# Tail of the kernel: the last residual tile computed in two column halves, with its row statistics and the final store rebalanced

A Trainium2 kernel in raw Bass, reviewed for correctness before it was run.

## The reference

~~~python
import jax, jax.numpy as jnp
from jax import lax
import numpy as np
D_MODEL = 2048
BATCH = 1
SEQ = 512
DEPTH = 1
HEAD_DIM = 64
N_HEADS_A = 16
N_HEADS_B = 16
N_KV_B = 2
REP_B = N_HEADS_B // N_KV_B
D_A = N_HEADS_A * HEAD_DIM
D_B = N_HEADS_B * HEAD_DIM
D_KV_B = N_KV_B * HEAD_DIM
D_MIX = D_A + D_B
IN_COLS = 3 * D_A + D_B + 2 * D_KV_B
N_ALIBI = N_HEADS_A + N_HEADS_B
DILATED_CFG = ((128, 1), (512, 4), (2048, 16))
SWA_WINDOW = 128
BLK = 128
D_FF = -(-(8 * D_MODEL) // (3 * 256)) * 256
EPS = 1e-6
kernel_name = "hybrid_dilated_swa_sink_alibi"
def rmsnorm(x, g):
    xf = x.astype(jnp.float32)
    y = xf * lax.rsqrt(jnp.mean(xf * xf, axis=-1, keepdims=True) + EPS)
    return (y * g.astype(jnp.float32)).astype(x.dtype)
def alibi_slopes():
    idx = jnp.arange(N_ALIBI, dtype=jnp.float32)
    s = jnp.exp2(-8.0 * (idx + 1.0) / N_ALIBI)
    return s[0::2], s[1::2]
def banded_parts(q, k, v, slopes, max_dist, pos_scale):
    n, g, r, L, dh = q.shape
    nb = -(-L // BLK)
    pad = nb * BLK - L
    q = jnp.pad(q, ((0, 0), (0, 0), (0, 0), (0, pad), (0, 0)))
    k = jnp.pad(k, ((0, 0), (0, 0), (BLK, pad), (0, 0)))
    v = jnp.pad(v, ((0, 0), (0, 0), (BLK, pad), (0, 0)))
    qb = q.reshape(n, g, r, nb, BLK, dh)
    kb = k.reshape(n, g, nb + 1, BLK, dh)
    vb = v.reshape(n, g, nb + 1, BLK, dh)
    kw = jnp.concatenate([kb[:, :, :-1], kb[:, :, 1:]], axis=3)
    vw = jnp.concatenate([vb[:, :, :-1], vb[:, :, 1:]], axis=3)
    scores = jnp.einsum('ngrbqd,ngbkd->ngrbqk', qb, kw).astype(jnp.float32) * (dh ** -0.5)
    qi = jnp.arange(BLK)[:, None]
    ki = jnp.arange(2 * BLK)[None, :]
    dist = qi + BLK - ki
    key_pos = jnp.arange(nb)[:, None, None] * BLK + ki[None] - BLK
    valid = (dist >= 0) & (dist <= max_dist) & (key_pos >= 0)
    bias = -slopes.astype(jnp.float32)[:, :, None, None, None] * (dist * pos_scale).astype(jnp.float32)
    logits = jnp.where(valid, scores + bias, -jnp.inf)
    m = jnp.max(logits, axis=-1, keepdims=True)
    p = jnp.exp(logits - m)
    s = jnp.sum(p, axis=-1, keepdims=True)
    num = jnp.einsum('ngrbqk,ngbkd->ngrbqd', p, vw.astype(jnp.float32))
    num = num.reshape(n, g, r, nb * BLK, dh)[:, :, :, :L]
    m = m.reshape(n, g, r, nb * BLK, 1)[:, :, :, :L]
    s = s.reshape(n, g, r, nb * BLK, 1)[:, :, :, :L]
    return num, m, s
def dilated_attention(q, k, v, slopes):
    b, h, s_len, dh = q.shape
    nums, ms, ss = [], [], []
    for window, d in DILATED_CFG:
        ls = s_len // d
        def to_sub(t):
            return t.reshape(b, h, ls, d, dh).transpose(3, 0, 1, 2, 4).reshape(d * b, h, ls, dh)
        def from_sub(t):
            c = t.shape[-1]
            return t[:, :, 0].reshape(d, b, h, ls, c).transpose(1, 2, 3, 0, 4).reshape(b, h, s_len, c)
        num, m, sm = banded_parts(to_sub(q)[:, :, None], to_sub(k), to_sub(v),
                                  slopes[:, None], window // d, d)
        nums.append(from_sub(num))
        ms.append(from_sub(m))
        ss.append(from_sub(sm))
    m_all = jnp.maximum(jnp.maximum(ms[0], ms[1]), ms[2])
    w = [jnp.exp(mi - m_all) for mi in ms]
    numer = nums[0] * w[0] + nums[1] * w[1] + nums[2] * w[2]
    denom = ss[0] * w[0] + ss[1] * w[1] + ss[2] * w[2]
    return numer / denom
def swa_sink_attention(q, k, v, slopes, sinks):
    num, m, s = banded_parts(q, k, v, slopes, SWA_WINDOW - 1, 1)
    sink = sinks.astype(jnp.float32)[None, :, :, None, None]
    m2 = jnp.maximum(m, sink)
    c = jnp.exp(m - m2)
    return (num * c) / (s * c + jnp.exp(sink - m2))
def setup_inputs(seed: int = 0) -> dict:
    key = jax.random.key(seed)
    ks = jax.random.split(key, 12)
    f32 = jnp.float32
    x = jax.random.normal(ks[0], (BATCH, SEQ, D_MODEL), f32)
    attn_norm = 1.0 + 0.05 * jax.random.normal(ks[1], (DEPTH, D_MODEL), f32)
    w_in = jax.random.normal(ks[2], (DEPTH, D_MODEL, IN_COLS), f32) * D_MODEL ** -0.5
    sinks = 0.5 * jax.random.normal(ks[3], (DEPTH, N_HEADS_B), f32)
    out_norm_a = 1.0 + 0.05 * jax.random.normal(ks[4], (DEPTH, D_A), f32)
    out_norm_b = 1.0 + 0.05 * jax.random.normal(ks[5], (DEPTH, D_B), f32)
    w_out = jax.random.normal(ks[6], (DEPTH, D_MIX, D_MODEL), f32) * D_MIX ** -0.5
    ffn_norm = 1.0 + 0.05 * jax.random.normal(ks[7], (DEPTH, D_MODEL), f32)
    w_gate = jax.random.normal(ks[8], (DEPTH, D_MODEL, D_FF), f32) * D_MODEL ** -0.5
    w_up = jax.random.normal(ks[9], (DEPTH, D_MODEL, D_FF), f32) * D_MODEL ** -0.5
    w_down = jax.random.normal(ks[10], (DEPTH, D_FF, D_MODEL), f32) * D_FF ** -0.5
    final_norm = 1.0 + 0.05 * jax.random.normal(ks[11], (D_MODEL,), f32)
    return {"x": x, "attn_norm": attn_norm, "w_in": w_in, "sinks": sinks,
            "out_norm_a": out_norm_a, "out_norm_b": out_norm_b, "w_out": w_out,
            "ffn_norm": ffn_norm, "w_gate": w_gate, "w_up": w_up, "w_down": w_down,
            "final_norm": final_norm}
def reference(x, attn_norm, w_in, sinks, out_norm_a, out_norm_b, w_out,
              ffn_norm, w_gate, w_up, w_down, final_norm):
    b, s_len, _ = x.shape
    slopes_a, slopes_b = alibi_slopes()
    slopes_b = slopes_b.reshape(N_KV_B, REP_B)
    for l in range(DEPTH):
        h = rmsnorm(x, attn_norm[l])
        proj = jnp.einsum('bsd,de->bse', h, w_in[l])
        c0, c1, c2 = D_A, 2 * D_A, 3 * D_A
        c3, c4 = c2 + D_B, c2 + D_B + D_KV_B
        qa = proj[..., :c0].reshape(b, s_len, N_HEADS_A, HEAD_DIM).transpose(0, 2, 1, 3)
        ka = proj[..., c0:c1].reshape(b, s_len, N_HEADS_A, HEAD_DIM).transpose(0, 2, 1, 3)
        va = proj[..., c1:c2].reshape(b, s_len, N_HEADS_A, HEAD_DIM).transpose(0, 2, 1, 3)
        qb = proj[..., c2:c3].reshape(b, s_len, N_KV_B, REP_B, HEAD_DIM).transpose(0, 2, 3, 1, 4)
        kb = proj[..., c3:c4].reshape(b, s_len, N_KV_B, HEAD_DIM).transpose(0, 2, 1, 3)
        vb = proj[..., c4:].reshape(b, s_len, N_KV_B, HEAD_DIM).transpose(0, 2, 1, 3)
        out_a = dilated_attention(qa, ka, va, slopes_a)
        out_a = out_a.transpose(0, 2, 1, 3).reshape(b, s_len, D_A).astype(x.dtype)
        out_b = swa_sink_attention(qb, kb, vb, slopes_b, sinks[l].reshape(N_KV_B, REP_B))
        out_b = out_b.transpose(0, 3, 1, 2, 4).reshape(b, s_len, D_B).astype(x.dtype)
        mix = jnp.concatenate([rmsnorm(out_a, out_norm_a[l]),
                               rmsnorm(out_b, out_norm_b[l])], axis=-1)
        x = x + jnp.einsum('bse,ed->bsd', mix, w_out[l])
        h = rmsnorm(x, ffn_norm[l])
        gate = jnp.einsum('bsd,df->bsf', h, w_gate[l])
        up = jnp.einsum('bsd,df->bsf', h, w_up[l])
        x = x + jnp.einsum('bsf,fd->bsd', jax.nn.silu(gate) * up, w_down[l])
    return rmsnorm(x, final_norm)
_drawn_inputs = setup_inputs
def setup_inputs(seed=0):
    import zlib
    import numpy as np
    out = dict(_drawn_inputs(seed))
    spreads = {}
    factors = {}
    for name, (base, spread) in spreads.items():
        noise = np.random.default_rng([zlib.crc32(name.encode()), seed]).standard_normal(out[name].shape)
        drawn = base * np.exp(spread * noise) if base else spread * noise
        out[name] = __import__('jax').numpy.asarray(drawn.astype(out[name].dtype))
    for name, factor in factors.items():
        out[name] = (out[name] * factor).astype(out[name].dtype)
    return out
~~~

## The kernel before

This version passed the check below.

Parts that the change does not touch are left out, as marked.

~~~python
import numpy as np
import concourse.bass as bass
from concourse import mybir
from concourse.alu_op_type import AluOpType as ALU
ACT = mybir.ActivationFunctionType
AX_X = mybir.AxisListType.X
F32 = mybir.dt.float32
F32R = mybir.dt.float32r
BYTES = 4
P = 128
SEQ = 512
D = 2048
DH = 64
HEADS = 16
D_A = HEADS * DH
D_KV = 2 * DH
IN_COLS = 2 * D_A + D_A + 2 * D_KV
FF = 5632
EPS = 1e-6
NT = SEQ // P
KD = D // P
NC = D // SEQ
PAIRS = HEADS // 2
RING = 4
AHEAD = RING - 1
UNIT = 512
WINDOW = 128
BIG = 1.0e30
FLOOR = 3.0e38
U_KVB = 0
U_FIRST = 8
U_PAIR = 20
PAIR_U = 12
U_OUT = U_PAIR + PAIR_U * (PAIRS - 1)
U_DOWN = U_OUT + 64
TILES = FF // P
CHUNK = 8
CHUNKS = (TILES - 4) // CHUNK
U_LAST = U_DOWN + 4 * CHUNK + 2 * CHUNK * (CHUNKS - 1)
G_MIX = 8
G_DOWN = G_MIX + NC
TAKEN_MIX = 4 * G_DOWN
TAKEN_CHUNK = TAKEN_MIX + 16
TAKEN_DOWN = TAKEN_CHUNK + 8 * (CHUNKS - 1)
DOUBLES = KD // 4
QUAD = 7
HALF = SEQ // 2
RING_T = 3
ALL_T = DOUBLES * TILES
FIRST = [(0, 0), (0, 1), (0, 2), (1, 0), (1, 1), (1, 2), (0, 3), (1, 3)]
MIX_PLACE = (1, 3, 2, 0)
LOOP_G = 6
BANK_Q, BANK_K, BANK_QB = 6, 4, 1
BANK_S = (2, 3)
BANK_PT, BANK_O = 5, 7
BANK_SQ = (5, 2)
BANK_G = (0, 4, 6, 1)
BANK_X = (2, 3, 5, 7)
BANK_SET = (BANK_G, BANK_X)
X_PARTS = ((0, 1), (1, 2), (2, 3), (3, 4), (4, 5), (5, 6), (6, 8), (8, 10), (10, 12), (12, 14), (14, 16))
X_ORDER = ("x0", "w0", "x1", "x2", "x3", "w1", "x4", "x5", "w2", "x6", "w3", "x7", "x8", "w4", "x9", "w5", "x10", "w6", "w7")
HEAD_START = (("h", 0), ("w", 0), ("h", 1), ("h", 2), ("h", 3), ("w", 1), ("h", 4), ("h", 5), ("w", 2), ("h", 6), ("h", 7),
              ("w", 3), ("h", 8), ("h", 9), ("w", 4), ("h", 10), ("h", 11), ("w", 5), ("h", 12), ("h", 13), ("w", 6), ("h", 14),
              ("h", 15), ("w", 7), ("f", 0), ("f", 1), ("f", 2), ("s", 0), ("s", 1))
CB_KB, CB_VB = 3 * PAIRS, 3 * PAIRS + 1
BANK_KB, BANK_VB = 2, 3
V1, V5, V6, V7, V3, V2, V4 = range(7)
V_UNITS = 28
V_BANK = ((0, 4), (5, 7), (2, 3), (0, 4), (2, 3), (5, 7), (0, 4))
BANK_Q0, BANK_K0, BANK_QB0, BANK_TURN = 1, 6, 1, 1
EARLY = tuple(("S", j) for j in range(4)) + sum(((("P", i), ("S", 4 + i)) for i in range(12)), ()) + tuple(("S", j) for j in range(16, 28))
WARM = 12
FIRST_SQ = NT
X_LOADED, X_SPILLED, X_BACK = 16, 32, 48
LAST = [(t, n) for n in range(NC) for t in (0, 1)] + [(t, n) for t in (2, 3) for n in range(NC)]
LAST_BANK = (0, 4, 6, 1, 2, 3, 5, 7)
FAST = 7
FAST_U = 2 * FAST
FAST_SUMS = 8
FAST_FROM = "xxyzyxz"
FAST_BANK = ((0, 4), (6, 1))
P5, P6, P7, P3, P1, P4, P2 = range(FAST)
SLOTS = (("S", 0), ("S", 1), ("P", 0), ("S", 2), ("P", 1), ("S", 3), ("P", 2), ("S", 4), ("P", 3), ("S", 5),
         ("P", 4), ("S", 6), ("P", 5), ("S", 7), ("P", 6), ("S", 8), ("P", 7), ("S", 9), ("S", 10), ("P", 8),
         ("S", 11), ("P", 9), ("S", 12), ("P", 10), ("S", 13), ("P", 11), ("P", 12), ("P", 13), ("P", 14), ("P", 15))
PRODUCTS = [(1, 6, 0, 0), (4, 0, 0, 1), (0, 4, 1, 0), (6, 3, 1, 1), (2, 5, 2, 0), (3, 1, 2, 1), (5, 2, 3, 0)]
BOTH, CROSS, OTHER, SPREAD = 0, 1, 2, 3
SEVEN = [(0, 4, 4), (6, 3, 5), (5, 2, 6), (2, 5, 1), (3, 1, 2), (1, 6, 0), (4, 0, 3)]
SEVEN_BANK = (0, 4, 6, 1, 2, 3, 5)
WIDE_ORDER = ((("both", 0, QUAD), ("low", 0, QUAD)), (("low", 0, QUAD), ("both", 0, QUAD)),
              (("both", 0, QUAD), ("low", 0, QUAD)), (("low", 0, 4), ("both", 0, QUAD), ("low", 4, QUAD)))
POSTS = 5
BANK_R2 = 7
SPREAD_T = 25
S_A = [(3, 2, 0, 0, 512, 768), (2, 3, 0, 0, 384, 384), (0, 3, 384, 0, 128, 0), (1, 2, 0, 0, 256, 128)]
S_B = [(0, 2, 0, 0, 128, 0), (1, 2, 128, 0, 256, 128), (2, 3, 0, 128, 256, 384), (3, 3, 256, 256, 256, 640)]
E_A = {b: (e, k0) for b, _, _, k0, _, e in S_A}
E_B = {b: (e, k0) for b, _, _, k0, _, e in S_B}
PT_A = [[(0, (0, 1, 2, 3), 0)], [(1, (1, 2, 3), 0), (3, (3,), 384)], [(2, (2, 3), 0)]]
PT_B = [[(0, (0, 1), 0), (1, (1, 2), 256)], [(2, (2, 3), 0), (3, (3,), 256)]]
ROUNDS = 10
HEAD = [("A", 0, 0), ("A", 1, 3), ("B", 0, 6), ("B", 1, 8)]
def build(nc, x, x_turned, gain_cols, w_in, w_v, sinks, w_out, w_gu, w_down, final_norm, c_dist, c_lnm, c_band, c_slope, c_ident, x_mid, gu_mid, out):
# ... lines 104 to 155 left out
    band = sb("band", [P, 2 * P], at=place_w)
    bias = sb("bias", [P, SEQ])
    probs = [sb(f"probs{i}", [P, 10 * P]) for i in range(2)]
    pt_hi = sb("pt_hi", [P, 2, SEQ], F32R)
    pt_lo = sb("pt_lo", [P, 2, SEQ], F32R)
    squares = sb("squares", [P, SEQ])
    sq_sum = {"A": sb("sq_a", [P, SEQ]), "B": sb("sq_b", [P, SEQ])}
    r_bc = sb("r_bc", [P, SEQ])
    low = sb("low", [P, 16])
    place_z, place_b = place_g + 4096, ends["bias"]
    x_row = [sb(f"x_row{t}", [P, D], at=at) for t, at in enumerate((place_z, place_b + 12288) * 2)]
    v_x = [sb(f"v_x{u}", [P, 2, SEQ], at=place_b + 4096 * u) for u in range(4)]
    v_y = [sb(f"v_y{u}", [P, 2, SEQ], at=at) for u, at in enumerate((ends["qB_both1"], ends["kB_both"], ends["proj1"]))]
    v_z = [sb(f"v_z{u}", [P, 2, SEQ], at=at) for u, at in enumerate((place_z + 8192, ends["qA_both1"], place_z, place_z + 4096))]
    vf_hi = [sb(f"vf_hi{q}", [P, SEQ], F32R, at=ends["kA_lo1"] + 2048 * q) for q in range(4)]
    vf_lo = [sb(f"vf_lo{q}", [P, SEQ], F32R, at=at)
             for q, at in enumerate((ends["vA_both"], ends["vA_both"] + 2048, ends["squares"], ends["squares"] + 2048))]
    vx_hi = [sb(f"vx_hi{q}", [P, 2, HALF], F32R, at=at) for q, at in enumerate((ends["o_low"], ends["lnm"]))]
    vx_lo = [sb(f"vx_lo{q}", [P, 2, HALF], F32R, at=at) for q, at in enumerate((ends["o_low"] + 2048, ends["kA_both1"]))]
    v_kept1 = sb("v_kept1", [P, 2, SEQ], at=place_b + 16384)
    neg_inv = sb("neg_inv", [P, NT])
    den = sb("den", [P, 16])
    inv_den = sb("inv_den", [P, 16])
    sink_exp = sb("sink_exp", [P, 8])
    T_SIZE, RAW_SIZE, S_SIZE = 14336, 9216, 7168
    place_t1 = place_x + 8192
    place_raw1, place_raw0 = place_t1 + T_SIZE, place_t1 + T_SIZE + RAW_SIZE
    place_s = place_raw0 + RAW_SIZE
    place_act2 = place_att
    place_s4 = place_att + 16384
    place_t0 = place_s4 + 2 * T_SIZE
    place_ez = place_t0 + T_SIZE
    x_mix = [sb(f"x_mix{n}", [P, NT, SEQ], at=place_x + 8192 * MIX_PLACE[n]) for n in range(NC)]
    y_a = sb("y_a", [P, NT, D], at=place_y)
    act2_hi = sb("act2_hi", [P, 4, SEQ], F32R, at=place_act2)
    act2_lo = sb("act2_lo", [P, 4, SEQ], F32R, at=place_act2 + 8192)
    places_s = [place_s + T_SIZE * j for j in range(4)] + [place_s4, place_s4 + T_SIZE, place_g, place_act2]
    s_two = [sb(f"s_two{j}", [P, QUAD, 2, HALF], F32R, at=places_s[j]) for j in range(KD // 2)]
    s_hi = [s_two[j][:, :, 0, :] for j in range(KD // 2)]
    s_lo = [s_two[j][:, :, 1, :] for j in range(KD // 2)]
    s_raws = [sb(f"s_raw{i}", [P, 9, HALF], at=at) for i, at in enumerate((place_ez, place_t1))]
    places_r = [place_raw0, place_raw1, place_w]
    places_t = [place_t0, place_t1, place_w + RAW_SIZE]
# ... lines 199 to 225 left out
    bank = [nc.alloc_psum_tensor(f"bank{i}", [P, 512], F32) for i in range(8)]
    def sem(name):
        return nc.alloc_semaphore(name)
# ... lines 229 to 275 left out
    G_ATTN, G_FFN, G_OUT = 0, KD, 2 * KD
# ... lines 277 to 314 left out
    def out_bank(g, n, t):
        return bank[BANK_SET[g * (n % 2)][t]]
    def last_weights(n, k):
        if n == 0:
            return w_hi[:, k, :], w_lo[:, k, :]
# ... lines 320 to 367 left out
    def _(sp):
# ... lines 369 to 389 left out
        def load_row(t):
            if t >= 2:
                sp.wait_ge(sq_done, t - 1)
            sp.dma_start(x_row[t][:, :], x2[P * t:P * (t + 1), :]).then_inc(row_loaded[t], 16)
        load_v(v_y[0], raw_vy[0], 1, 1, 0)
# ... lines 395 to 408 left out
        load_unit_in(11)
        sp.wait_ge(sq_done, FIRST_SQ)
        load_v(v_x[3], raw_vx[3], 1, 2, 3)
        load_v(v_z[2], raw_vz[2], 2, 2, 2)
# ... lines 413 to 524 left out
                    u = (e - 13) // 2
                    sp.wait_ge(f_lo_done, fast_count(c, 2 * P1 + u))
                    load_quarter("y", raw_y, c + 1, u, 1, 0)
                if e in (17, 19):
                    u = (e - 17) // 2
                    sp.wait_ge(f_lo_done, fast_count(c, 2 * P4 + u))
                    load_quarter("x", raw_x, c + 1, u, 1, 2)
                if e in (21, 23):
                    u = (e - 21) // 2
                    sp.wait_ge(f_lo_done, fast_count(c, 2 * P2 + u))
                    load_quarter("z", raw_z, c + 1, u, 2, 2)
                if e in (24, 26):
                    u = (e - 24) // 2
                    sp.wait_ge(f_sum_done, sums_count(c + 1, 2 * P5 + u))
                    load_quarter("y", raw_y, c + 1, u, 1, 2)
        for unit in range(U_LAST + 7, U_LAST + 16):
            load_unit(unit)
        for t in range(NT - 1):
            sp.wait_ge(scaled, t + 1)
            sp.dma_start(out2[P * t:P * (t + 1), :], x_res[:, t, :]).then_inc(stored, 16)
        sp.wait_ge(scaled, NT)
        sp.dma_start(out2[P * (NT - 1):SEQ, 0:D // 2], x_res[:, NT - 1, 0:D // 2]).then_inc(stored, 16)
        sp.wait_ge(stored, 16 * (NT + 1))
    @block.tensor
    def _(pe):
        def three(out_ap, st_hi, st_lo, mv_hi, mv_lo, start, stop):
            nc.tensor.matmul(out_ap, st_hi, mv_hi, start=start, stop=False, skip_group_check=True)
            nc.tensor.matmul(out_ap, st_lo, mv_hi, start=False, stop=False, skip_group_check=True)
            return nc.tensor.matmul(out_ap, st_hi, mv_lo, start=False, stop=stop, skip_group_check=True)
        def turn_mix(n):
            pe.wait_ge(grp_taken, 4 * (G_MIX + n) + 4)
            for q in range(NT):
                b = mix_bank(n, q)
                for t in range(NT):
                    mm = nc.tensor.transpose(b[:, P * t:P * (t + 1)], x_mix[n][:, t, P * q:P * (q + 1)], ident[:, :])
                mm.then_inc(xt_ready, 1)
        def spread_r(wide, count, b):
            pe.wait_ge(wide_done, count)
            for t in range(NT):
                mm = nc.tensor.transpose(bank[b][:, P * t:P * (t + 1)], wide[:, t, :], ident[:, :])
            mm.then_inc(rbc_ready, 1)
        def tall_unit(u4, j, b, hh, hl):
            pe.wait_ge(w_lo_done, 4 * u4 + j + 1)
# ... lines 568 to 607 left out
        def out_unit(g, s):
# ... lines 609 to 615 left out
            for t in range(NT):
                if k == 0 and g == 1 and n > 1:
                    pe.wait_ge(grp_taken, 16 + 4 * (n - 2) + t + 1)
                elif k == 0 and g + n > 0 and (g, n) != (1, 1):
                    pe.wait_ge(grp_taken, 16 * g + 4 * n + t - 3)
                elif k == 0 and g == 0:
                    pe.wait_ge(acc_taken, 3 * PAIRS + {BANK_Q: 0, BANK_K: 1, BANK_QB: 2}.get(BANK_G[t], 0))
# ... lines 623 to 626 left out
        def mix_unit(n, k):
# ... lines 628 to 631 left out
            for t in range(NT):
                if k == 0 and n < 2:
                    pe.wait_ge(grp_taken, 4 * (G_MIX - 2 + n) + t + 1)
                elif k == 0 and n > 1:
                    pe.wait_ge(s_raw_done, 10 * (n - 1))
# ... lines 637 to 677 left out
        def down_unit(c, s):
# ... lines 679 to 684 left out
            for t in range(NT):
# ... lines 686 to 689 left out
                elif k == 0 and c == 0:
                    pe.wait_ge(grp_taken, group_taken(0, n - 2) + t + 1)
                elif k == 0:
                    pe.wait_ge(grp_taken, group_taken(c, n) - 4 + t + 1)
                mm = wide_products(t, mix_bank(n, t), down_hi[:, k, :], down_lo[:, k, :], k, k % 4, k == 0, k == 7)
                if k == 7 and t < NT - 1:
                    mm.then_inc(grp_ready, 1)
            mm.then_inc(w_used, 1)
        def fast_unit(c, j):
# ... lines 699 to 706 left out
            if u == 0 and c == 1 and p < 2:
                pe.wait_ge(grp_taken, group_taken(0, NC - 1))
            elif u == 0 and c == 1:
                pe.wait_ge(kept, 2 * (p - 1))
# ... lines 711 to 889 left out
            if g < 2:
                pe.wait_ge(s_lo_done, 2 * d + 2)
            if g < 2:
                double(j)
            else:
                double_wide(j)
            if j == 0:
                turn_mix(NC - 1)
            if j == SPREAD_T:
                pe.wait_ge(bank_taken, 8)
                spread_r(r2_wide, 2, BANK_R2)
        for s in range(32):
            down_unit(0, s)
        for c in range(1, CHUNKS):
            for kind, s in SLOTS:
                if kind == "P":
                    down_unit(c, s)
                else:
                    fast_unit(c, s)
        for m, (t, n) in enumerate(LAST):
            if m % 2 and m < 8:
                continue
            todo = [(m, t), (m + 1, t + 1)] if m < 8 else [(m, t)]
            for k in range(4):
                if m < 8:
                    pe.wait_ge(w_lo_done, U_LAST + 4 * n + k + 1)
                if m == 0:
                    pe.wait_ge(act_lo_done, 16 + CHUNK * CHUNKS + k + 1)
                for mi, ti in todo:
                    if k == 0 and mi < 8:
                        if mi < 4:
                            pe.wait_ge(kept, FAST_U * (CHUNKS - 1))
                        else:
                            pe.wait_ge(grp_taken, TAKEN_DOWN)
                    elif k == 0:
                        pe.wait_ge(grp_taken, TAKEN_DOWN + mi - 7)
                    b, ts = bank[LAST_BANK[mi % 8]], slice(P * ti, P * (ti + 1))
                    wh, wl = last_weights(n, k)
                    mm = three(b[:, :], down_hi[:, k, ts], down_lo[:, k, ts], wh, wl, k == 0, k == 3)
                    if k == 3:
                        mm.then_inc(last_ready, 1)
    @block.scalar
    def _(act):
# ... lines 933 to 941 left out
        def x_square(src, n, out_ap, before):
            for t in range(NT):
                if before + 4 * n + t > 0:
                    act.wait_ge(sq_done, before + 4 * n + t)
                nc.scalar.activation(out_ap, src[:, t, :], ACT.Square,
                                     accum_out=sums[:, t, n:n + 1]).then_inc(sq_done, 1)
        def q_high(kind, src, count, done):
            act.wait_ge(acc_taken, count)
            for h in range(2):
                own = slice(DH * h, DH * (h + 1))
                nc.scalar.activation(q_both[kind][h][own, :], src[own, :], ACT.Copy).then_inc(done, 1)
        def k_high(count, swap):
            act.wait_ge(acc_taken, count)
# ... lines 955 to 958 left out
        def exps(a, h, blocks, i0):
# ... lines 960 to 962 left out
            for i, (b, bk, c0, _, keys, e) in enumerate(blocks):
# ... lines 964 to 968 left out
                nc.scalar.activation(probs[h % 2][:, e:e + keys], bank[bk][:, c0:c0 + keys], ACT.Exp,
                                     bias=low[:, col], scale=-1.0, accum_out=den[:, col]).then_inc(exp_done, 1)
            if kind == "B":
                nc.scalar.activation(sink_exp[:, 4 * h - 8:4 * h - 4], low[:, 4 * h:4 * h + 4], ACT.Exp,
# ... lines 973 to 987 left out
        def o_square(a, j):
# ... lines 989 to 991 left out
            nc.scalar.activation(squares[:, :], o_t[:, bass.ds(PAIRS * j + a, 1), :].rearrange("p o c -> p (o c)"),
                                 ACT.Square).then_inc(o_sq_done, 1)
        def kb_high(kv):
            own = slice(DH * kv, DH * (kv + 1))
# ... lines 996 to 1071 left out
        def v_keep(p):
# ... lines 1073 to 1075 left out
            for tp in range(2):
                dst = v_kept1[:, tp, :] if p == V1 else v_kept5(tp)
                src = bank[V_BANK[p][tp]][:, :]
                nc.scalar.activation(dst, src if p == V1 else src.rearrange("p (a c) -> p a c", c=HALF), ACT.Copy).then_inc(v_moved, 1)
        def v_seed(p):
            if p == V6:
# ... lines 1082 to 1133 left out
        def square_row(t):
            act.wait_ge(row_loaded[t], 16)
            nc.scalar.activation(x_row[t][:, :], x_row[t][:, :], ACT.Square, accum_out=sums[:, t, 0:1]).then_inc(sq_done, 1)
        def raw_copy(dst, b, used):
            act.wait_ge(w_used, used)
# ... lines 1139 to 1212 left out
        def s_gained(j):
# ... lines 1214 to 1216 left out
            if j == 5:
                act.wait_ge(x_moved[0], X_SPILLED)
                act.wait_ge(x_moved[2], X_SPILLED)
                act.wait_ge(sq_done, FIRST_SQ + 12)
            elif j > 0:
                act.wait_ge(s_lo_done, j)
            g0, g1 = (gains[:, G_FFN + i:G_FFN + i + 1] for i in (k, k + 2))
            top, low = mix_bank(n, q), mix_bank(n, q + 2)
            for slot, b, half, g in ((8, top, 0, g0), (7, top, 1, g0), (1, low, 0, g1), (0, low, 1, g1),
                                     (2, low, 1, neg_gain[:, k + 2:k + 3])):
                nc.scalar.activation(s_raws[j == 5][:, slot, :], b[:, HALF * half:HALF * (half + 1)], ACT.Copy, scale=g).then_inc(s_raw_done, 1)
        def spill_mix(n):
            act.wait_ge(grp_taken, 4 * (G_MIX + n) + 4)
            act.dma_start(x_mid[:, 512 * n:512 * (n + 1)].rearrange("(t p) c -> p t c", p=P), x_mix[n][:, :, :]).then_inc(x_moved[n], 16)
        def t_high(i, j):
# ... lines 1232 to 1242 left out
        def take_halves(gj):
# ... lines 1244 to 1246 left out
            else:
                act.wait_ge(x_moved[NC - 1], X_SPILLED)
                act.wait_ge(sq_done, FIRST_SQ + 16)
            for which, slots in ((BOTH, slice(0, 4, 3)), (CROSS, slice(4, 6)), (OTHER, slice(1, 3)), (SPREAD, slice(6, 7))):
                b = half_banks(gj, which)
# ... lines 1252 to 1254 left out
        def take_products(i, gj, i0=0, i1=QUAD):
            g = LOOP_G * i + gj
            for p in range(i0, i1):
# ... lines 1258 to 1266 left out
                else:
                    act.wait_ge(t_used, used_by(i, gj))
                nc.scalar.activation(part_low[:, slot, :], b[:, HALF:2 * HALF], ACT.Copy).then_inc(bank_taken, 1)
                nc.scalar.activation(part[:, slot, :], b[:, 0:HALF], ACT.Copy).then_inc(bank_taken, 1)
        for g in range(2):
            for s in range(16):
                split(*ahead(U_OUT // 4 + 4 * g + s // 4, s % 4))
                if g == 0:
# ... lines 1275 to 1280 left out
                    if s == 3:
                        for t in range(NT):
                            wait_group(act, 0, t, U_OUT + 3)
                            nc.scalar.activation(y_a[:, t, 0:512], bank[BANK_G[t]][:, :], ACT.Copy).then_inc(grp_taken, 1)
                if g == 1 and s == 0:
                    o_lower(PAIRS - 1, 3)
# ... lines 1287 to 1291 left out
        for n in range(NC):
            for k in range(8):
# ... lines 1294 to 1310 left out
                if n == 2 and k == 5:
                    act.wait_ge(x_moved[1], X_SPILLED)
                    act.wait_ge(y_done, 16)
                    act.wait_ge(sq_done, FIRST_SQ + 8)
                    act.wait_ge(xt_ready, 8)
                    for dst, src in double_loads(0, 0, 0):
                        act.dma_start(dst, src).then_inc(t_loaded[0], 16)
                if n == 3 and k == 2:
                    act.wait_ge(x_moved[2], X_SPILLED)
                    act.wait_ge(xt_ready, 12)
                    act.wait_ge(sq_done, FIRST_SQ + 12)
                    for dst, src in double_loads(1, 0, 1):
                        act.dma_start(dst, src).then_inc(t_loaded[1], 16)
# ... lines 1324 to 1360 left out
        def down_high(i, k):
# ... lines 1362 to 1366 left out
            else:
                act.wait_ge(w_used, unit_of(i - 1, 8 + k) + 1)
                act.wait_ge(f_used, fast_count(i - 1, 2 * P1 + 1 if k < 4 else 2 * P2 + 1))
            nc.scalar.activation(down_hi[:, k, :], gu_tile(i, k)[:, 0, :], ACT.Copy).then_inc(act_hi_done, 1)
        def ahead_down(c, s):
            unit = unit_of(c, s) + AHEAD
# ... lines 1373 to 1421 left out
        def down(c):
            next_tiles = CHUNK if c < CHUNKS - 1 else 4
            for e in range(len(SLOTS)):
# ... lines 1425 to 1446 left out
                if c == CHUNKS - 1 and e == 20:
                    act.wait_ge(f_used, fast_count(c, 2 * P3 + 1))
                    act.dma_start(g_fin[:, :], final_norm.partition_broadcast(P)).then_inc(gfin_loaded, 16)
        nc.scalar.activation(tick[:, 0:8], half[:, :], ACT.Silu).then_inc(tables_loaded, 1)
        act.wait_ge(t_used, ALL_T - 2)
# ... lines 1452 to 1461 left out
        silu(0, 3)
        down_first()
        for c in range(1, CHUNKS):
            down(c)
        def squares_of(m0, count):
            for m in range(m0, m0 + count):
                t, n = LAST[m]
                act.wait_ge(grp_taken, TAKEN_DOWN + m + 1)
                act.wait_ge(sq_done, FIRST_SQ + 16 + m)
                nc.scalar.activation(junk_last[:, :], x_res[:, t, 512 * n:512 * (n + 1)], ACT.Square,
                                     accum_out=sums[:, t, n:n + 1]).then_inc(sq_done, 1)
        split(U_LAST // 4, AHEAD)
        done = 0
        act.wait_ge(f_lo_done, FAST_U * (CHUNKS - 1))
        act.wait_ge(act_lo_done, 16 + CHUNK * CHUNKS)
        for j in range(4, 16):
            act.wait_ge(raw_loaded[j % 4], 16 * (U_LAST // 4 + j // 4 + 1))
            nc.scalar.activation(last_hi[:, j - 4, :], raw[:, j % 4, :], ACT.Copy).then_inc(w_hi_done, 1)
            if j in (9, 13):
                squares_of(done, 2)
                done += 2
        squares_of(done, 16 - done)
        act.wait_ge(inv_done, 7)
        act.wait_ge(gained, NC)
        nc.scalar.activation(x_res[:, NT - 1, D // 2:D], o_fin[:, 2:4, :].rearrange("p a c -> p (a c)"), ACT.Copy,
                             scale=inv[:, NT - 1:NT]).then_inc(scaled_act, 1)
        act.wait_ge(scaled_act, 1)
        act.dma_start(out2[P * (NT - 1):SEQ, D // 2:D], x_res[:, NT - 1, D // 2:D]).then_inc(stored, 16)
    @block.vector
    def _(dve):
        def split(u4, s):
            dve.wait_ge(w_hi_done, 4 * u4 + s + 1)
            nc.vector.tensor_tensor(w_lo[:, s, :], raw[:, s, :], w_hi[:, s, :].bitcast(F32), ALU.subtract).then_inc(w_lo_done, 1)
        def x_low(k):
            dve.wait_ge(xt_hi_done, k + 1)
            nc.vector.scalar_tensor_tensor(h_lo[:, k, :], x_first[:, k, :], gains[:, G_ATTN + k:G_ATTN + k + 1],
                                           h_hi[:, k, :].bitcast(F32), ALU.mult, ALU.subtract).then_inc(xt_lo_done, 1)
        def low_half(dst, src, hi, q, count, done):
            dve.wait_ge(q, count)
            nc.vector.tensor_tensor(dst, src, hi.bitcast(F32), ALU.subtract).then_inc(done, 1)
        def q_low(kind, src, q, count, done):
            dve.wait_ge(q, count)
            for h in range(2):
                own, other = slice(DH * h, DH * (h + 1)), slice(DH * (1 - h), DH * (2 - h))
                b = q_both[kind][h]
                nc.vector.tensor_tensor(b[other, :], src[own, :], b[own, :].bitcast(F32), ALU.subtract).then_inc(done, 1)
        def row_means(count):
            dve.wait_ge(sq_done, FIRST_SQ + 16 * (count - 1))
            nc.vector.tensor_reduce(total[:, :], sums[:, :, 0:1 if count == 1 else NC], AX_X, ALU.add).then_inc(total_done, 1)
            dve.wait_ge(total_done, count)
            nc.vector.tensor_scalar(mean[:, 0:NT], total[:, :], 1.0 / D, EPS, ALU.mult, ALU.add).then_inc(mean_done, 1)
        def widen_r(wide, scale):
            for t in range(NT):
                ins = nc.vector.tensor_scalar(wide[:, t, :], ones[:, :], scale[:, t:t + 1], None, ALU.mult)
            ins.then_inc(wide_done, 1)
        def take(dst, b, factor, used):
            dve.wait_ge(w_used, used)
            nc.vector.scalar_tensor_tensor(dst, bank[b][:, :], factor, r_bc[:, :], ALU.mult, ALU.mult).then_inc(acc_taken, 1)
        def scale_raw(dst, factor, moved):
            dve.wait_ge(v_moved, moved)
            nc.vector.scalar_tensor_tensor(dst[:, :], dst[:, :], factor, r_bc[:, :], ALU.mult, ALU.mult).then_inc(acc_taken, 1)
        def set_bias(a, h):
            kind, odd, _ = HEAD[h]
            col = slope[:, bass.ds((0 if kind == "A" else HEADS) + 2 * a + odd, 1)]
            if kind == "A":
                nc.vector.scalar_tensor_tensor(bias[:, :], dist[:, :], col, lnm[:, :], ALU.mult, ALU.subtract).then_inc(bias_done, 1)
            else:
                nc.vector.tensor_scalar(bias[:, 0:2 * P], band[:, :], col, None, ALU.mult).then_inc(bias_done, 1)
        def lows(a, h, blocks, i0):
            kind = HEAD[h][0]
# ... lines 1532 to 1701 left out
        def early():
            for e, (kind, j) in enumerate(EARLY):
# ... lines 1704 to 1723 left out
                if e == 12:
                    dve.wait_ge(ones_done, 2)
                    dve.wait_ge(inv_done, 1)
                    widen_r(o_low[:, :].rearrange("p (t c) -> p t c", c=P), inv)
                    nc.vector.tensor_scalar(neg_inv[:, :], inv[:, 0:NT], -1.0, None, ALU.mult).then_inc(v_added, 1)
                if e == 15:
                    dve.wait_ge(rbc_ready, 1)
# ... lines 1731 to 1755 left out
                if e == 39:
                    nc.vector.tensor_scalar(neg_gain[:, :], gains[:, G_FFN:G_FFN + KD], -1.0, None, ALU.mult).then_inc(neg_gain_done, 1)
        dve.wait_ge(gains_loaded, 16)
        for what, m in HEAD_START:
# ... lines 1760 to 1767 left out
        def act_low(g, k):
            dst, hi = (act_lo, act_hi) if g < 3 else (act2_lo, act2_hi)
            dve.wait_ge(act_hi_done, 4 * g + k + 1)
            nc.vector.scalar_tensor_tensor(dst[:, k, :], o_t[:, 4 * g + k, :],
                                           gains[:, G_OUT + 4 * g + k:G_OUT + 4 * g + k + 1],
                                           hi[:, k, :].bitcast(F32), ALU.mult, ALU.subtract).then_inc(act_lo_done, 1)
        early()
        dve.wait_ge(consts_loaded, 16 * 5)
        nc.vector.tensor_scalar(neg_sink[:, :], sink[:, :], -1.0, None, ALU.mult).then_inc(neg_done, 1)
        dve.wait_ge(neg_done, 1)
        for p in range(1, PAIRS):
# ... lines 1779 to 1837 left out
        for g in range(2):
            for s in range(16):
# ... lines 1840 to 1851 left out
                if g == 1 and s == 3:
# ... lines 1853 to 1856 left out
                    dve.wait_ge(ssq_summed, 2)
                    nc.vector.tensor_scalar(mean[:, :], ssq[:, :], 1.0 / D_A, EPS, ALU.mult, ALU.add).then_inc(mean_done, 1)
                if s == 0 and g > 0:
                    act_low(g, 3)
# ... lines 1861 to 1912 left out
        def six_groups(i):
            for j in range(8, 32):
# ... lines 1915 to 1923 left out
                if first and j == 17:
                    dve.wait_ge(inv_done, 3)
                    nc.vector.tensor_copy(r2_sign[:, 0:2], inv[:, 0:2]).then_inc(sign_done, 1)
                    nc.vector.tensor_scalar(r2_sign[:, 2:4], inv[:, 2:4], -1.0, None, ALU.mult).then_inc(sign_done, 1)
                    dve.wait_ge(sign_done, 2)
                    widen_r(r2_wide, r2_sign)
# ... lines 1930 to 1933 left out
        def gate_scaled(i, k):
            dve.wait_ge(gu_loaded[k], 16 * (i + 1))
            gate = gu_tile(i, k)[:, 0, :]
            nc.vector.tensor_tensor(gate, gate, r2_bc[:, :], ALU.mult).then_inc(gs_done, 1)
        def gate_times_up(i, k):
            dve.wait_ge(silu_done, 8 * i + k + 1)
            gu = gu_tile(i, k)
            nc.vector.tensor_tensor(gu[:, 0, :], gu[:, 0, :], gu[:, 1, :], ALU.mult).then_inc(act_done, 1)
        def down_low(i, k):
            low_half(down_lo[:, k, :], gu_tile(i, k)[:, 0, :], down_hi[:, k, :], act_hi_done, 16 + 8 * i + k + 1, act_lo_done)
# ... lines 1944 to 1990 left out
        def add_fast(p, half, n):
            for tp in range(2):
                t = tp + 2 * half
                xt = x_res[:, t, 512 * n:512 * (n + 1)]
                nc.vector.scalar_tensor_tensor(xt, m_sum[:, p, tp, :], r2_sign[:, t:t + 1], xt, ALU.mult, ALU.add).then_inc(joined, 1)
        def add_down(c, n, t):
            cols = slice(512 * n, 512 * (n + 1))
# ... lines 1998 to 2000 left out
            nc.vector.scalar_tensor_tensor(x_res[:, t, cols], mix_bank(n, t)[:, :], r2_sign[:, t:t + 1], x_res[:, t, cols],
                                           ALU.mult, ALU.add).then_inc(grp_taken, 1)
        def down_first():
            for s in range(32):
# ... lines 2005 to 2109 left out
        dve.wait_ge(joined, 15)
        def add_last(m):
            t, n = LAST[m]
            cols = slice(512 * n, 512 * (n + 1))
            dve.wait_ge(last_ready, m + 1)
            nc.vector.scalar_tensor_tensor(x_res[:, t, cols], bank[LAST_BANK[m % 8]][:, :], r2_sign[:, t:t + 1], x_res[:, t, cols],
                                           ALU.mult, ALU.add).then_inc(grp_taken, 1)
            if t == NT - 1:
                dve.wait_ge(grp_taken, TAKEN_DOWN + m + 1)
                nc.vector.tensor_tensor(o_fin[:, n, :], x_res[:, t, cols], g_fin[:, cols], ALU.mult).then_inc(gained, 1)
        def finish_mean(t, squares_done):
            dve.wait_ge(sq_done, FIRST_SQ + 16 + squares_done)
            nc.vector.tensor_reduce(total[:, t:t + 1], sums[:, t, :], AX_X, ALU.add).then_inc(total_done, 1)
            dve.wait_ge(total_done, 3 + t)
            nc.vector.tensor_scalar(mean[:, t:t + 1], total[:, t:t + 1], 1.0 / D, EPS, ALU.mult, ALU.add).then_inc(mean_done, 1)
        def finish_rows(t):
            dve.wait_ge(inv_done, 4 + t)
            nc.vector.scalar_tensor_tensor(x_res[:, t, :], x_res[:, t, :], inv[:, t:t + 1], g_fin[:, :],
                                           ALU.mult, ALU.mult).then_inc(scaled, 1)
        m = 0
        for j in range(4, 16):
            dve.wait_ge(w_hi_done, U_LAST + j + 1)
            nc.vector.tensor_tensor(last_lo[:, j - 4, :], raw[:, j % 4, :], last_hi[:, j - 4, :].bitcast(F32), ALU.subtract).then_inc(w_lo_done, 1)
            if j in (7, 11, 15):
                add_last(m)
                add_last(m + 1)
                m += 2
        add_last(6)
        add_last(7)
        finish_mean(0, 8)
        finish_mean(1, 8)
        add_last(8)
        add_last(9)
        finish_rows(0)
        add_last(10)
        add_last(11)
        finish_rows(1)
        finish_mean(2, 12)
        add_last(12)
        finish_rows(2)
        for m in range(13, 16):
            add_last(m)
        finish_mean(3, 16)
        dve.wait_ge(inv_done, 7)
        dve.wait_ge(gained, NC)
        nc.vector.tensor_scalar(x_res[:, NT - 1, 0:D // 2], o_fin[:, 0:2, :].rearrange("p a c -> p (a c)"),
                                inv[:, NT - 1:NT], None, ALU.mult).then_inc(scaled, 1)
    @block.gpsimd
    def _(pool):
        def invert(count, cols):
            pool.wait_ge(mean_done, count)
            nc.gpsimd.tensor_tensor(inv[:, cols], mean[:, cols], half[:, cols], ALU.pow).then_inc(inv_done, 1)
        def scale_rows(a, h):
            pool.wait_ge(inv_den_done, 4 * a + h + 1)
            nc.gpsimd.tensor_tensor(tick[:, 16 + h:17 + h], half[:, 0:1], half[:, 0:1], ALU.add)
            for b, _, _, _, keys, e in (S_A if HEAD[h][0] == "A" else S_B):
                row = probs[h % 2][:, e:e + keys]
                nc.gpsimd.tensor_scalar(row, row, inv_den[:, 4 * h + b:4 * h + b + 1], 1.0, ALU.mult, ALU.mult).then_inc(p_ready, 1)
        def add_squares(a, j):
            s = sq_sum["AB"[j]][:, :]
            pool.wait_ge(o_sq_done, 2 * a + j + 1)
            nc.gpsimd.tensor_tensor(s, s, squares[:, :], ALU.add).then_inc(sq_added, 1)
        def attend(a):
            scale_rows(a, 0)
            if not (isinstance(a, int) and a == 0):
                add_squares(a - 1, 1)
            scale_rows(a, 1)
# ... lines 2177 to 2183 left out
        for u in range(4):
            for k in (2 * u, 2 * u + 1, 2 * u + 8, 2 * u + 9):
                pool.wait_ge(xt_lo_done, max(k, 2 * u + 9) + 1)
                nc.gpsimd.tensor_scalar(x_first[:, k, :], x_first[:, k, :], gains[:, G_ATTN + k:G_ATTN + k + 1], 1.0,
                                        ALU.mult, ALU.mult).then_inc(x_gained, 1)
        nc.gpsimd.dma_start(ident[:, :], c_ident).then_inc(ident_loaded, 16)
        for dst, src in ((band, c_band), (slope, c_slope), (sink, sinks[0, :].partition_broadcast(P))):
# ... lines 2191 to 2226 left out
def constants():
# ... lines 2228 to 2236 left out
    slope = np.tile(np.concatenate([s[0::2], s[1::2]])[None, :], (P, 1)).astype(np.float32)
    return {"c_dist": dist, "c_lnm": lnm, "c_band": band, "c_slope": np.ascontiguousarray(slope),
            "c_ident": np.eye(P, dtype=np.float32)}
INPUTS = ["x", "sinks", "w_out", "w_down", "final_norm"]
# ... lines 2241 to 2250 left out
def kernel(**inputs):
# ... lines 2252 to 2258 left out
    for name, a in given.items():
        arrays[f"in_{name}"] = a
        args[name] = nc.dram_tensor(f"in_{name}", a.shape, mybir.dt.from_np(a.dtype), kind="ExternalInput").ap()
    args["x_mid"] = nc.dram_tensor("x_mid", (SEQ, D), F32, kind="Internal").ap()
    args["gu_mid"] = nc.dram_tensor("gu_mid", (TILES, P, 2 * SEQ), F32, kind="Internal").ap()
    args["out"] = nc.dram_tensor("out_x", (1, SEQ, D), F32, kind="ExternalOutput").ap()
# ... lines 2265 to 2268 left out
~~~

## The change

The change shortens the chain of dependent work after the last matmul. Tile m = 15 is computed as two 256-column halves, so the residual add, the gain multiply and the square of the first half overlap with the matmuls of the second. The mean of the last row block is built in steps: three finished blocks first, then one half at a time, with partial sums in the new tile `last_sq`. The final scaling of that row block, shared between the Vector and Scalar engines, and its store are divided at column `OWN = 1216` instead of at the middle.

~~~diff
--- before.py
+++ after.py
@@ -73,8 +73,9 @@
 FIRST_SQ = NT
 X_LOADED, X_SPILLED, X_BACK = 16, 32, 48
 LAST = [(t, n) for n in range(NC) for t in (0, 1)] + [(t, n) for t in (2, 3) for n in range(NC)]
 LAST_BANK = (0, 4, 6, 1, 2, 3, 5, 7)
+OWN = 1216
 FAST = 7
 FAST_U = 2 * FAST
 FAST_SUMS = 8
 FAST_FROM = "xxyzyxz"
@@ -173,8 +174,9 @@
     vx_hi = [sb(f"vx_hi{q}", [P, 2, HALF], F32R, at=at) for q, at in enumerate((ends["o_low"], ends["lnm"]))]
     vx_lo = [sb(f"vx_lo{q}", [P, 2, HALF], F32R, at=at) for q, at in enumerate((ends["o_low"] + 2048, ends["kA_both1"]))]
     v_kept1 = sb("v_kept1", [P, 2, SEQ], at=place_b + 16384)
     neg_inv = sb("neg_inv", [P, NT])
+    last_sq = sb("last_sq", [P, 4])
     den = sb("den", [P, 16])
     inv_den = sb("inv_den", [P, 16])
     sink_exp = sb("sink_exp", [P, 8])
     T_SIZE, RAW_SIZE, S_SIZE = 14336, 9216, 7168
@@ -542,9 +544,9 @@
         for t in range(NT - 1):
             sp.wait_ge(scaled, t + 1)
             sp.dma_start(out2[P * t:P * (t + 1), :], x_res[:, t, :]).then_inc(stored, 16)
         sp.wait_ge(scaled, NT)
-        sp.dma_start(out2[P * (NT - 1):SEQ, 0:D // 2], x_res[:, NT - 1, 0:D // 2]).then_inc(stored, 16)
+        sp.dma_start(out2[P * (NT - 1):SEQ, 0:OWN], x_res[:, NT - 1, 0:OWN]).then_inc(stored, 16)
         sp.wait_ge(stored, 16 * (NT + 1))
     @block.tensor
     def _(pe):
         def three(out_ap, st_hi, st_lo, mv_hi, mv_lo, start, stop):
@@ -907,8 +909,18 @@
                 else:
                     fast_unit(c, s)
         for m, (t, n) in enumerate(LAST):
             if m % 2 and m < 8:
+                continue
+            if m == 15:
+                pe.wait_ge(grp_taken, TAKEN_DOWN + m - 7)
+                for h in range(2):
+                    for k in range(4):
+                        wh, wl = last_weights(n, k)
+                        cols, ts = slice(HALF * h, HALF * (h + 1)), slice(P * t, P * (t + 1))
+                        mm = three(bank[LAST_BANK[m % 8]][:, cols], down_hi[:, k, ts], down_lo[:, k, ts], wh[:, cols], wl[:, cols],
+                                   k == 0, k == 3)
+                    mm.then_inc(last_ready, 1)
                 continue
             todo = [(m, t), (m + 1, t + 1)] if m < 8 else [(m, t)]
             for k in range(4):
                 if m < 8:
@@ -1479,15 +1491,20 @@
             nc.scalar.activation(last_hi[:, j - 4, :], raw[:, j % 4, :], ACT.Copy).then_inc(w_hi_done, 1)
             if j in (9, 13):
                 squares_of(done, 2)
                 done += 2
-        squares_of(done, 16 - done)
+        squares_of(done, 15 - done)
+        for h in range(2):
+            act.wait_ge(grp_taken, TAKEN_DOWN + 16 + h)
+            act.wait_ge(sq_done, FIRST_SQ + 31 + h)
+            nc.scalar.activation(junk_last[:, 0:HALF], x_res[:, NT - 1, D - 512 + HALF * h:D - 512 + HALF * (h + 1)], ACT.Square,
+                                 accum_out=last_sq[:, h:h + 1]).then_inc(sq_done, 1)
         act.wait_ge(inv_done, 7)
-        act.wait_ge(gained, NC)
-        nc.scalar.activation(x_res[:, NT - 1, D // 2:D], o_fin[:, 2:4, :].rearrange("p a c -> p (a c)"), ACT.Copy,
+        act.wait_ge(gained, NC + 1)
+        nc.scalar.activation(x_res[:, NT - 1, OWN:D], o_fin[:, :, :].rearrange("p a c -> p (a c)")[:, OWN:D], ACT.Copy,
                              scale=inv[:, NT - 1:NT]).then_inc(scaled_act, 1)
         act.wait_ge(scaled_act, 1)
-        act.dma_start(out2[P * (NT - 1):SEQ, D // 2:D], x_res[:, NT - 1, D // 2:D]).then_inc(stored, 16)
+        act.dma_start(out2[P * (NT - 1):SEQ, OWN:D], x_res[:, NT - 1, OWN:D]).then_inc(stored, 16)
     @block.vector
     def _(dve):
         def split(u4, s):
             dve.wait_ge(w_hi_done, 4 * u4 + s + 1)
@@ -2146,14 +2163,32 @@
         finish_rows(1)
         finish_mean(2, 12)
         add_last(12)
         finish_rows(2)
-        for m in range(13, 16):
-            add_last(m)
-        finish_mean(3, 16)
+        add_last(13)
+        add_last(14)
+        def add_half(h):
+            cols = slice(D - 512 + HALF * h, D - 512 + HALF * (h + 1))
+            dve.wait_ge(last_ready, 16 + h)
+            nc.vector.scalar_tensor_tensor(x_res[:, NT - 1, cols], bank[LAST_BANK[7]][:, HALF * h:HALF * (h + 1)], r2_sign[:, NT - 1:NT],
+                                           x_res[:, NT - 1, cols], ALU.mult, ALU.add).then_inc(grp_taken, 1)
+            dve.wait_ge(grp_taken, TAKEN_DOWN + 16 + h)
+            nc.vector.tensor_tensor(o_fin[:, NC - 1, HALF * h:HALF * (h + 1)], x_res[:, NT - 1, cols], g_fin[:, cols], ALU.mult).then_inc(gained, 1)
+        dve.wait_ge(sq_done, FIRST_SQ + 31)
+        nc.vector.tensor_reduce(total[:, NT - 1:NT], sums[:, NT - 1, 0:NC - 1], AX_X, ALU.add).then_inc(total_done, 1)
+        dve.wait_ge(total_done, 6)
+        nc.vector.tensor_scalar(last_sq[:, 2:3], total[:, NT - 1:NT], 1.0 / D, EPS, ALU.mult, ALU.add).then_inc(total_done, 1)
+        add_half(0)
+        dve.wait_ge(sq_done, FIRST_SQ + 32)
+        dve.wait_ge(total_done, 7)
+        nc.vector.tensor_scalar(last_sq[:, 3:4], last_sq[:, 0:1], 1.0 / D, last_sq[:, 2:3], ALU.mult, ALU.add).then_inc(total_done, 1)
+        add_half(1)
+        dve.wait_ge(sq_done, FIRST_SQ + 33)
+        dve.wait_ge(total_done, 8)
+        nc.vector.tensor_scalar(mean[:, NT - 1:NT], last_sq[:, 1:2], 1.0 / D, last_sq[:, 3:4], ALU.mult, ALU.add).then_inc(mean_done, 1)
         dve.wait_ge(inv_done, 7)
-        dve.wait_ge(gained, NC)
-        nc.vector.tensor_scalar(x_res[:, NT - 1, 0:D // 2], o_fin[:, 0:2, :].rearrange("p a c -> p (a c)"),
+        dve.wait_ge(gained, NC + 1)
+        nc.vector.tensor_scalar(x_res[:, NT - 1, 0:OWN], o_fin[:, :, :].rearrange("p a c -> p (a c)")[:, 0:OWN],
                                 inv[:, NT - 1:NT], None, ALU.mult).then_inc(scaled, 1)
     @block.gpsimd
     def _(pool):
         def invert(count, cols):
~~~

## The check

The check is the build for the chip, then a run in the instruction-level simulator with its race detector on. The run must end, and the outputs must be finite and agree with the reference within bounds. The ways it can end:

A. it passes
B. a data race: two accesses to the same memory (SBUF, PSUM or DRAM) that nothing orders, a PSUM bank conflict among them
C. a semaphore race: a wait that different increments can meet, or an increment or clear that is not ordered with a wait and can change what the wait sees
D. deadlock or hang: instructions wait on each other for ever, whether the build finds the cycle, the simulator stops, or the run times out
E. NaN or inf turns up in an output or on the way
F. wrong values: finite, but they differ from the reference by more than the check allows
G. a read of memory that was never written or still holds another tile's data, or an access out of bounds
H. the build refuses the kernel: no space, an operand or instruction that the hardware rules do not allow, or a check of the builder such as low-precision accumulation
I. the chip stops the program with an error

## The review, before the run

**PSUM bank 7 (highest risk).** `LAST_BANK[15 % 8]` is 7, and both halves go to `bank[LAST_BANK[m % 8]][:, cols]`. They are columns 0:256 and 256:512 of the same 2 KiB bank, on all 128 partitions.

The tensor engine waits once, `pe.wait_ge(grp_taken, TAKEN_DOWN + m - 7)`, which covers the old contents from m = 7. It then issues 12 matmuls for h = 0, raises `last_ready` to 16, and issues 12 more for h = 1 with no wait between the halves.

The Vector engine leaves `dve.wait_ge(last_ready, 16 + h)` with h = 0 and reads `bank[LAST_BANK[7]][:, 0:256]`. Nothing orders that read against the h = 1 matmuls into the same bank, and the overlap is the purpose of the split. Before the change, one `last_ready` increment followed the whole bank, so the bank was quiet when it was read.

The columns are disjoint, so no byte is shared. The Trainium skill's page "PSUM — Partial Sum Buffer" says disjointness does not help. A TensorE write and a VectorE read on one bank and quadrant at once are a collision even at disjoint columns, and guarding must be by bank and quadrant. A detector that tracks banks will report it. The second half would need another bank, or a wait for the first read.

**Accumulation bits.** The h = 1 matmul with `start` at k = 0 clears the written-bits of the whole bank, but not the data. Half 0 has finished accumulating by then, so its values survive. Safe in value.

**Semaphore counts.**
- `last_ready`: 15 increments for m = 0..14, then 16 and 17. The waits are 16 and 17. Safe.
- `grp_taken`: TAKEN_DOWN + 15 after `add_last(14)`, then +16 and +17. The Scalar engine waits for +16 and +17. Safe.
- `sq_done`: `squares_of(done, 15 - done)` starts at done = 4 and ends at FIRST_SQ + 31. The halves make 32 and 33. The Vector waits are 31, 32, 33. Safe.
- `total_done`: 5 after `finish_mean(2, 12)`, then 6, 7, 8, each waited for before its result is read. Safe.
- `mean_done` still gets one increment for the last block, so `inv_done` 7 keeps its meaning.
- `gained`: three from `add_last`, two from `add_half`, equal to NC + 1 at both waits.
- `stored`: three row stores plus two, 80 = 16 * (NT + 1).

**Deadlock.** `add_half(1)` comes after the Vector wait for `sq_done` 32, which needs only `add_half(0)`. The tensor engine needs nothing from this chain beyond `grp_taken` TAKEN_DOWN + 8. No cycle.

**SBUF hazards.** The Scalar square of half 0 reads columns 1536:1792, and `add_half(1)` writes 1792:2048. The final writes 0:1216 and 1216:2048 are disjoint. Both follow `gained` NC + 1 and `inv_done` 7, which lies behind every square. `junk_last` is reused only behind `sq_done`.

**Placement of `last_sq`.** It takes 16 bytes among attention-phase tiles (`neg_inv`, `den`). Many later buffers are laid over explicit addresses, and the allocator is not shown. An overlap with a tail buffer, or lack of space, cannot be excluded, but the size makes it unlikely.

**Numerics and operands.** The mean is the sum of three times 1/D, plus EPS, plus two halves, each times 1/D. This is the same quantity as before. `sums[:, NT - 1, 0:NC - 1]` covers m = 12, 13, 14. `tensor_scalar` with one immediate and one [P, 1] operand is already used on GpSimd in `scale_rows`, in the other order. Slicing the flattened `o_fin` at OWN is contiguous.

**Least trust:** the Vector read of half 0 of bank 7 while the tensor engine writes half 1. The remaining doubt is whether the detector works on banks or only on bytes.

A 27%, B 62%, C 1%, D 1%, E 1%, F 2%, G 2%, H 3%, I 1%.

Forecast: B.

## The result

The version failed with a data race.

~~~text
PsumBankConflict: PSUM bank conflict (core 0): DVE READ(bank7) and the earlier PE WRITE(bank7) both use PSUM bank 7, partitions 0-31, and nothing orders them: the earlier instruction is PE instruction #10300 and engine DVE is only synchronized with PE instructions through #10288. Two engines may not access one 2048-byte PSUM bank within the same 32-partition quadrant at the same time, reads included and whether or not their bytes overlap (here partitions 0-127 on PE and 0-127 on DVE): the bank is one single-ported RAM per partition and the hardware does not arbitrate. On trn2 the NEFF runs to completion and NRT reports TRAINIUM_NC_ERROR_TYPE_PSUM_COLLISION (NRT_EXEC_COMPLETED_WITH_ERR, code 1004), a colliding read can return corrupted data and a colliding Activation or DVE write is mostly dropped; measured for every pairing of a PE write, an Activation read or write and a DVE read or write in one block, clean across quadrants and across banks. Order the two with a semaphore wait, or put them on different banks. (neuron-cc's scheduler fences such pairs, in a pass concourse does not run; Tile serializes the accesses to each PSUM bank.)
Prior Instruction I-13298 :  PE Matmult out=[dt.float32@bank7_set+256:[[512, 128], [1, 256]]] in=[dt.float32r@last_lo_201_set+5888:[[6144, 128], [1, 256]], dt.float32r@down_hi_177_set+1920:[[4096, 128], [1, 128]]] start_tensor_calc=False stop_tensor_calc=True tile_size=(128, 128) tile_position=(0, 0)  update:S[last_ready]++1
Current Instruction I-20289 : DVE TensorScalarPtr wait:S[last_ready]>=16 out=[dt.float32@x_res_179_set+7680:[[8192, 128], [1, 256]]] in=[dt.float32@bank7_set:[[512, 128], [1, 256]], dt.float32@r2_sign_63_set+3:[[4, 128], [1, 1]], dt.float32@x_res_179_set+7680:[[8192, 128], [1, 256]]] op0=AluOpType.mult reverse0=False op1=AluOpType.add reverse1=False apply_transpose=False is_tensor_scalar_addr=False is_scalar_tensor_tensor=True is_tensor_tensor_scan=False negate_second_output=False  update:S[grp_taken]++1
~~~

## The repair

A later version passed the same check. Against the failing version:

~~~diff
--- before.py
+++ after.py
@@ -906,24 +906,24 @@
             for kind, s in SLOTS:
                 if kind == "P":
                     down_unit(c, s)
                 else:
                     fast_unit(c, s)
         for m, (t, n) in enumerate(LAST):
             if m % 2 and m < 8:
                 continue
             if m == 15:
-                pe.wait_ge(grp_taken, TAKEN_DOWN + m - 7)
                 for h in range(2):
+                    pe.wait_ge(grp_taken, TAKEN_DOWN + 8 + h)
                     for k in range(4):
                         wh, wl = last_weights(n, k)
                         cols, ts = slice(HALF * h, HALF * (h + 1)), slice(P * t, P * (t + 1))
-                        mm = three(bank[LAST_BANK[m % 8]][:, cols], down_hi[:, k, ts], down_lo[:, k, ts], wh[:, cols], wl[:, cols],
+                        mm = three(bank[LAST_BANK[7 - 7 * h]][:, cols], down_hi[:, k, ts], down_lo[:, k, ts], wh[:, cols], wl[:, cols],
                                    k == 0, k == 3)
                     mm.then_inc(last_ready, 1)
                 continue
             todo = [(m, t), (m + 1, t + 1)] if m < 8 else [(m, t)]
             for k in range(4):
                 if m < 8:
                     pe.wait_ge(w_lo_done, U_LAST + 4 * n + k + 1)
                 if m == 0:
                     pe.wait_ge(act_lo_done, 16 + CHUNK * CHUNKS + k + 1)
@@ -2163,19 +2163,19 @@
         finish_rows(1)
         finish_mean(2, 12)
         add_last(12)
         finish_rows(2)
         add_last(13)
         add_last(14)
         def add_half(h):
             cols = slice(D - 512 + HALF * h, D - 512 + HALF * (h + 1))
             dve.wait_ge(last_ready, 16 + h)
-            nc.vector.scalar_tensor_tensor(x_res[:, NT - 1, cols], bank[LAST_BANK[7]][:, HALF * h:HALF * (h + 1)], r2_sign[:, NT - 1:NT],
+            nc.vector.scalar_tensor_tensor(x_res[:, NT - 1, cols], bank[LAST_BANK[7 - 7 * h]][:, HALF * h:HALF * (h + 1)], r2_sign[:, NT - 1:NT],
                                            x_res[:, NT - 1, cols], ALU.mult, ALU.add).then_inc(grp_taken, 1)
             dve.wait_ge(grp_taken, TAKEN_DOWN + 16 + h)
             nc.vector.tensor_tensor(o_fin[:, NC - 1, HALF * h:HALF * (h + 1)], x_res[:, NT - 1, cols], g_fin[:, cols], ALU.mult).then_inc(gained, 1)
         dve.wait_ge(sq_done, FIRST_SQ + 31)
         nc.vector.tensor_reduce(total[:, NT - 1:NT], sums[:, NT - 1, 0:NC - 1], AX_X, ALU.add).then_inc(total_done, 1)
         dve.wait_ge(total_done, 6)
         nc.vector.tensor_scalar(last_sq[:, 2:3], total[:, NT - 1:NT], 1.0 / D, EPS, ALU.mult, ALU.add).then_inc(total_done, 1)
         add_half(0)
         dve.wait_ge(sq_done, FIRST_SQ + 32)
~~~

## Which parts matter

Each of these was run through the same check:

- only the part of the repair at lines 915 to 917 (from `pe.wait_ge(grp_taken, TAKEN_DOWN + m - 7)`) of the failing version: failed with a data race, as before
- only the part of the repair at lines 920 to 920 (from `mm = three(bank[LAST_BANK[m % 8]][:, cols], down_hi[:, k, ts], down_lo`) of the failing version: failed with a data race ("PsumBankConflict: PSUM bank conflict (core 0): PE WRITE(bank0) and the earlier DVE READ(bank0) both use PSUM bank 0, partitions 0-31, and nothing orders them: the earlier instruction is DVE instruction #2365 and engine PE is only synchronized with DVE instructions through #2360. Two engines may not access one 2048-byte PSUM bank within the same 32-partition quadrant at the same time, reads included and whether or not their bytes overlap (here partitions 0-127 on DVE and 0-127 on PE): the bank is one single-ported RAM per partition and the hardware does n")
- only the part of the repair at lines 2172 to 2172 (from `nc.vector.scalar_tensor_tensor(x_res[:, NT - 1, cols], bank[LAST_BANK[`) of the failing version: failed with a data race, as before
- the repair without its part at lines 915 to 917 (from `pe.wait_ge(grp_taken, TAKEN_DOWN + m - 7)`) of the failing version: failed with a data race ("PsumBankConflict: PSUM bank conflict (core 0): PE WRITE(bank0) and the earlier DVE READ(bank0) both use PSUM bank 0, partitions 0-31, and nothing orders them: the earlier instruction is DVE instruction #2365 and engine PE is only synchronized with DVE instructions through #2360. Two engines may not access one 2048-byte PSUM bank within the same 32-partition quadrant at the same time, reads included and whether or not their bytes overlap (here partitions 0-127 on DVE and 0-127 on PE): the bank is one single-ported RAM per partition and the hardware does n")
- the repair without its part at lines 920 to 920 (from `mm = three(bank[LAST_BANK[m % 8]][:, cols], down_hi[:, k, ts], down_lo`) of the failing version: failed with a data race, as before
- the repair without its part at lines 2172 to 2172 (from `nc.vector.scalar_tensor_tensor(x_res[:, NT - 1, cols], bank[LAST_BANK[`) of the failing version: gave wrong values ("output 0 (1, 512, 2048): relative error 2.946e-02 (under 2e-2 is asked for); farthest at (0, 446, 1859): -1.6864361763000488 for -2.4646239280700684")

## Why

**The fault.** In the failing version both halves of tile m = 15 go to one bank. The matmuls write `bank[LAST_BANK[m % 8]][:, cols]`, and `LAST_BANK[7]` is 7, so h = 0 fills columns 0:256 of bank 7 and h = 1 fills columns 256:512.

The loop over h has no wait inside it. The only wait, `pe.wait_ge(grp_taken, TAKEN_DOWN + m - 7)`, stands before it and protects what m = 7 left in the bank.

On the Vector side, `add_half(0)` waits for `last_ready` 16 and reads `bank[LAST_BANK[7]][:, HALF * h:HALF * (h + 1)]`. The sixteenth increment comes from the last matmul of h = 0, so the read is ordered after half 0 and unordered against half 1.

**The message.** Each half issues four values of k times three products, which is 12 matmuls. The tool says DVE is synchronized with PE through #10288 and names #10300 as the conflict, a distance of 12.

So #10288 is the last matmul of h = 0 and #10300 the last of h = 1. The printed operands agree. The output is at `bank7_set+256`. The stationary offset 1920 = 3 * 512 + 384 is k = 3, t = 3. The moving offset 5888 = 11 * 512 + 256 is the last weight tile at column 256. The reader waits for `S[last_ready]>=16` and starts at column 0 of bank 7. No bytes are shared; the conflict is over the bank.

**The repair.** It has three parts, and the runs show that all three are needed.

- `bank[LAST_BANK[7 - 7 * h]]` in the matmuls sends half 1 to bank 0. The read of half 0 and the writes of half 1 then no longer share a bank. The repair without it still races on bank 7.
- `pe.wait_ge(grp_taken, TAKEN_DOWN + 8 + h)` inside the loop protects bank 0. Its last reader is `add_last(8)`, which raises `grp_taken` to TAKEN_DOWN + 9. The old wait stops at TAKEN_DOWN + 8. The repair without this part fails on bank 0: PE is synchronized through DVE #2360 and the reader is #2365. `add_last(7)`, then two `finish_mean` calls of two instructions each, then `add_last(8)` give exactly that distance of five. This wait alone leaves the bank 7 race, since TAKEN_DOWN + 9 says nothing about the read of half 0, which raises `grp_taken` to TAKEN_DOWN + 16.
- The same index in `add_half` lets the Vector engine read half 1 where it now is. Without it the run gave wrong values. The read then takes columns 256:512 of bank 7, where m = 7 was the last writer. The farthest element, row 446 and column 1859, lies in the row block and column half that `add_half(1)` writes.

This cures the fault. The read of half 0 and the writes of half 1 are now in different banks, and the overlap the split aims at is kept.

**Unrelated lines.** `OWN`, `last_sq`, the stepwise mean, the `gained` count of NC + 1 and the two stores are unchanged in the version that passed.

**Not settled.** The runs do not show how often the read and the half 1 writes would really meet in time. Keeping bank 7 and making h = 1 wait for `grp_taken` TAKEN_DOWN + 16 should also order the pair, at the price of the overlap with the residual add of half 0 (not run).

## On a chip

Yes, whenever the read of half 0 falls while half 1 is being written. The skill page "PSUM — Partial Sum Buffer" reports that a TensorE write with a VectorE read on one bank and quadrant, disjoint columns included, ends with status 1004, and that colliding reads mostly get wrong data. No chip run of this kernel is shown, so whether the two meet on every execute is open.

## The review in hindsight

The review was right in letter and place. The deciding step was to put numbers on the bank index and then ask what stands between the halves: "It then issues 12 matmuls for h = 0, raises `last_ready` to 16, and issues 12 more for h = 1 with no wait between the halves." The tool's distance from #10288 to #10300 is that same 12. The review then refused to let disjoint columns close the suspicion and applied the rule by bank and quadrant.

Its counts of `last_ready`, `grp_taken`, `sq_done`, `total_done`, `gained` and `stored` also hold; none of the increments they count changed in the repair.

The one thin place is the remedy, "The second half would need another bank, or a wait for the first read." Another bank alone is not enough. The run with only the bank index changed in the matmuls failed on bank 0, because `add_last(8)` reads that bank and the old wait covers only m = 7. `LAST_BANK[m % 8]` gives bank 0 to m = 8, so this could be read from the code.

## What to carry to other kernels

When a tile is split so that its first part is consumed while the second is still being computed, check that the parts lie in different PSUM banks. Disjoint columns of one bank within the same 32-partition quadrant do not count as separate between two engines. When a part moves to another bank, find that bank's last reader and raise the writer's wait to cover it, and change the consumer's bank index with the producer's. Here, leaving out the wait gave a new conflict, and leaving out the consumer's index gave finite wrong values.
